# A change to a kernel

A Trainium2 kernel in raw Bass. Each change is traced through the code before it is run; then its result is given, and at the end why.

## The inputs

From the reference program:

~~~python
D_MODEL = 1024
BATCH = 1
SEQ = 256
DEPTH = 2
GRID_W = 64
CTX_LEN = 256
N_MIXERS = 4
N_MOD = 9
BLOCK_Q = 128
ROPE_BASE = 10000.0
EPS = 1e-6
NEG_INF = -1e30
D_FF = 2816
GQA_HEADS = 16
GQA_KV_HEADS = 4
GQA_HEAD_DIM = 64
GQA_WINDOW = 128
DIFF_HEADS = 8
DIFF_HEAD_DIM = 64
HGRN_HEADS = 8
HGRN_KEY_DIM = 128
HGRN_VAL_DIM = D_MODEL // HGRN_HEADS
HGRN_CHUNK = 64
MLA_HEADS = 16
MLA_Q_LORA = 256
MLA_KV_LORA = 256
MLA_NOPE = 64
MLA_ROPE = 32
MLA_V_DIM = 64
RET_HEADS = 4
RET_DK = 128
RET_DV = 128
RET_CHUNK = 128
RET_THETA = 10000.0
DIL_HEADS = 8
DIL_DH = 64
DIL_PATTERNS = ((128, 1), (512, 4), (2048, 16))
DIL_BLOCK = 128
ROPE_THETA = 500000.0
ROT_DIM = DIL_DH // 4
GLA_HEADS = 4
GLA_DK = (D_MODEL // 2) // GLA_HEADS
GLA_DV = D_MODEL // GLA_HEADS
GLA_LOWRANK = 16
GLA_TAU = 16.0
GLA_CHUNK = 64
FFN_HIDDEN = 2816
EVEN_IN = sum(EVEN_SIZES)
EVEN_MIX = RET_HEADS * RET_DV + DIL_HEADS * DIL_DH
GLA_IN = sum(GLA_SIZES)
GLA_MIX = GLA_HEADS * GLA_DV
def setup_inputs(seed=0):
    out = dict(first_inputs(seed))
    for name, value in second_inputs(seed + 1).items():
        if name != "x":
            out[name + "_2"] = value
    return out
def setup_inputs(seed=0):
    import zlib
    import numpy as np
    out = dict(_drawn_inputs(seed))
    spreads = {}
    factors = {'gqa_sinks': 8.0, 'diff_subln_w': 2.794, 'gla_b_a_2': 2.782}
    for name, (base, spread) in spreads.items():
        noise = np.random.default_rng([zlib.crc32(name.encode()), seed]).standard_normal(out[name].shape)
        drawn = base * np.exp(spread * noise) if base else spread * noise
        out[name] = jnp.asarray(drawn.astype(out[name].dtype))
    for name, factor in factors.items():
        out[name] = (out[name] * factor).astype(out[name].dtype)
    return out
~~~

## The kernel

This version passes the check below. Parts that the changes do not touch are left out, as marked.

~~~python
import math
from contextlib import ExitStack
import numpy as np
import concourse.bass as bass
from concourse import mybir
F32 = mybir.dt.float32
F32R = mybir.dt.float32r
U32 = mybir.dt.uint32
ACTF = mybir.ActivationFunctionType
ALU = mybir.AluOpType
AX = mybir.AxisListType
P = 128
S = 256
D = 1024
DT = D // P
FF = 2816
FT = FF // P
KH = FT // 2
NMOD = 9
EPS = 1e-6
NEG = -1e30
H_GQA, KV_GQA, HD = 16, 4, 64
H_DIFF = 8
LAMBDA_INIT = 0.8 - 0.6 * math.exp(-0.3 * 1)
H_RET, H_DIL = 4, 8
H_GLA, GLA_DV, GLA_C, GLA_R = 4, 256, 64, 16
ADA_FIRST = 20
ADA_TILES = NMOD * DT
def rope_rotation(dim, half, period):
    r = np.zeros((P, P), np.float32)
    for base in range(0, P, period):
        for block in range(0, dim, 2 * half):
            for j in range(half):
                lo, hi = base + block + j, base + block + half + j
                r[hi, lo] = -1.0
                r[lo, hi] = 1.0
    return r
def rope_angles(kind):
    pos = np.arange(S, dtype=np.float32)
    if kind == "axial":
# ... lines 41 to 43 left out
        return np.tile(ang, (1, 2)).T
# ... lines 45 to 51 left out
    return np.tile(one, (1, 2)).T
def constants():
    c = {}
    i, j = np.arange(S)[:, None], np.arange(S)[None, :]
    for kind in ("axial", "ret", "dil"):
# ... lines 57 to 83 left out
    c["gla_mask"] = np.tile(inside, (1, 2)).astype(np.uint32)
    return {k: np.ascontiguousarray(v.astype(v.dtype if v.dtype == np.uint32 else np.float32)) for k, v in c.items()}
COLS = {"norm_w": 48, "final_norm_w": 8, "ada_b": 144, "pre2": 16, "mix2": 16, "post2": 16, "final2": 8,
        "subln": 1, "sinks": 16}
COL_AT = dict(zip(COLS, np.cumsum([0] + list(COLS.values()))[:-1].tolist()))
N_COLS = sum(COLS.values())
class Gemm:
    def __init__(self, kind, iters, k, t, src, rhs=None, ready=None, dst=None, gate=None, hid0=0, i0=0, ada=None):
        self.kind, self.iters, self.k, self.t, self.src, self.rhs, self.ready = kind, iters, k, t, src, rhs, ready
        self.dst, self.gate, self.hid0, self.i0 = dst, gate, hid0, i0
        self.ada = ada
        if kind == "ada":
            self.order = [("a", b) for b in range(4)]
        elif ada is None:
            self.order = [("w", b) for b in range(4)]
        else:
            self.order = [(x, b) for b in range(4) for x in "wa"]
        self.n = len(self.order)
        self.p0 = self.e0 = self.r0 = self.a0 = 0
def build(nc, A):
    ctx = ExitStack()
    with ctx:
        def sem(name):
            return ctx.enter_context(nc.semaphore(name))
        def sb(name, shape, dt=F32, stack=ctx):
            return stack.enter_context(nc.sbuf_tensor(name, shape, dt))
        xT = sb("xT", [P, DT, 2 * S])
        XH = sb("XH", [P, DT, 2 * S], F32R)
        XL = sb("XL", [P, DT, 2 * S], F32R)
        raw = sb("raw", [P, 4, KH, P])
        WH = sb("WH", [P, 4, KH, P], F32R)
        WL = sb("WL", [P, 4, KH, P], F32R)
        mods = sb("mods", [P, 2 * ADA_TILES, 2])
        scaleA = sb("scaleA", [P, 2, 3, DT, 2])
        gates = sb("gates", [P, 2, 3, DT, 2])
        halves = sb("halves", [P, 2, DT])
        cols = sb("cols", [P, N_COLS])
        csil = sb("csil", [P, DT, 2])
        c4 = sb("c4", [P, DT, 4], F32R)
        ones_d = sb("ones_d", [P, P])
        ones_e = sb("ones_e", [P, P])
        ones_1 = sb("ones_1", [P, P])
        ident = sb("ident", [P, P])
        sq = sb("sq", [P, 2, 2 * S])
        rstd = sb("rstd", [P, 2 * S])
        tn = sb("tn", [P, 2, 2 * S])
        sg = sb("sg", [P, 2, 2 * S])
        hf = tn
        eps = sb("eps", [P, 1])
        token = sb("token", [P, 16])
        def arena(*specs):
            stack = ExitStack()
            got = [sb(n, s, d, stack) for n, s, d in specs]
            stack.close()
            return got
        HH, HL = arena(("HH", [P, FT, 2 * S], F32R), ("HL", [P, FT, 2 * S], F32R))
        att_tiles = lambda n: [(f"{n}_s", [P, 4, 512], F32), (f"{n}_p", [P, 2, 512], F32),
                               (f"{n}_pt", [P, 2, 512], F32), (f"{n}_small", [P, 64, 8], F32)]
        rope_t = lambda n: [(f"{n}_cos", [P, S], F32), (f"{n}_sin", [P, S], F32), (f"{n}_rot", [P, P], F32)]
        (g_proj, g_ks, g_vn, g_o, g_mask, g_swap, g_rt, g_nsink, g_cos, g_sin, g_rot, *g_att) = arena(
# ... lines 144 to 155 left out
         a_wr, a_wh, a_wl) = arena(
            ("a_proj", [P, 24, S], F32), ("a_vn", [P, 2, 1024], F32), ("a_kn", [P, 2, 512], F32),
            ("a_o", [P, 8, S], F32), ("a_la", [P, 2, 512], F32), ("a_zm", [P, 2, 512], F32),
            ("a_b", [P, 4, S], F32), ("a_el", [P, 4, S], F32),
            ("a_st", [P, 2, 3, S], F32), ("a_sm", [P, 2, S], F32), ("a_sum", [P, P], F32), ("a_mask", [P, S], U32),
            ("a_low", [GLA_R, S], F32), ("a_w2", [GLA_R, 512], F32), ("a_ba", [1, 512], F32),
            ("a_wr", [P, DT, P], F32), ("a_wh", [P, DT, P], F32R), ("a_wl", [P, DT, P], F32R))
        a_eb = a_zm[:, :, :].rearrange("p a (h n) -> p (a h) n", h=2)
        a_en = a_b
        bank = [ctx.enter_context(nc.psum_tensor(f"bank{i}", [P, 512], F32)) for i in range(8)]
        in_loaded = sem("in_loaded")
        raw_ready = [sem(f"raw_ready{b}") for b in range(4)]
        ada_half = sem("ada_half")
        ada_out = sem("ada_out")
        c_high, c_low = sem("c_high"), sem("c_low")
        csil_ready = sem("csil_ready")
        setup_done = sem("setup_done")
        h_done = sem("h_done")
        split_done = sem("split_done")
        piece_done = sem("piece_done")
        act_bank = sem("act_bank")
        dve_bank = sem("dve_bank")
        res_done = sem("res_done")
        hid_high = sem("hid_high")
        hid_low = sem("hid_low")
        sq_ready = sem("sq_ready")
        sq_sum = sem("sq_sum")
        n_root = sem("n_root")
        n_mul = sem("n_mul")
# ... lines 185 to 190 left out
        out_done = sem("out_done")
        def rows(w):
            return w.rearrange("(k p) n -> p k n", p=P)
        gemms = []
        state = {"p0": 0, "e0": 0, "r0": 0, "norms": 0, "hid": 0, "split": 0, "a0": 0}
        steps = []
        def add(g):
            g.p0, g.e0, g.r0, g.a0 = state["p0"], state["e0"], state["r0"], state["a0"]
            state["p0"] += g.n * g.iters
            if g.kind == "res":
                state["r0"] += (2 if g.k == KH else 4) * g.iters
            elif g.kind != "ada":
                state["e0"] += g.iters
            if g.ada is not None:
                state["a0"] += g.iters
            gemms.append(g)
            steps.append(("gemm", g))
            return g
        def x_in(k, t):
            return XH[:, k, 0:t], XL[:, k, 0:t]
        def hid_in(k, t):
            return HH[:, k, 0:t], HL[:, k, 0:t]
        def norm(t, weight, shift=None, mode="split"):
            n = dict(i=state["norms"], t=t, weight=weight, shift=shift, mode=mode, h0=state["split"],
                     last=gemms[-1] if gemms[-1].kind == "res" and steps[-1][0] != "norm" else None)
            state["norms"] += 1
            state["split"] += DT if mode == "split" else 0
            steps.append(("norm", n))
            return n
        def ada_norm(l, n, t):
            return norm(t, lambda k, half: scaleA[:, l, n, k, half:half + 1],
                        lambda k, half: mods[:, l * ADA_TILES + 3 * n * DT + k, half:half + 1])
        def plain_norm(name, l, mode="split"):
            at = COL_AT[name] + DT * l
            return norm(S, lambda k, half: cols[:, at + k:at + k + 1], None, mode)
        def ada_src(i, b, tile):
            layer = tile // ADA_TILES
            return rows(A["ada_w"][layer])[:, :, bass.ds(i * 512 + ((tile + b) * P - layer * ADA_TILES * P), P)]
        def ffn(n, t, gate, wg, wu, wd, ada=((KH, None),)):
            wg, wu, wd = rows(wg), rows(wu), rows(wd)
            ready, hid0, i0 = (lambda k: (n_low, n["h0"] + k + 1)), state["hid"], 0
            for iters, tile in ada:
                def src(i, kind, b, i0=i0, tile=tile):
                    if kind == "w":
                        return (wg, wu)[b % 2][:, :, bass.ds((i + i0) * 256 + b // 2 * P, P)]
                    return ada_src(i, b, tile)
                add(Gemm("up", iters, DT, t, src, x_in, ready, hid0=hid0, i0=i0, ada=tile))
                i0 += iters
            if ada[0][1] is not None:
                derive(ada[0][1], {ADA_FIRST: A1, A1: A2, A2: 2 * ADA_TILES}[ada[0][1]])
            add(Gemm("res", 4, KH, t, lambda i, _, b: wd[:, KH * (b % 2):KH * (b % 2) + KH, bass.ds(i * 256 + b // 2 * P, P)],
                     hid_in, lambda k: (hid_low, hid0 + k + 3), gate=gate))
            state["hid"] += FT
            steps.append(("ffn_end", None))
        def proj(n, w, iters, t, dst, col0=0):
            w = rows(w)
            return add(Gemm("proj", iters, DT, t, lambda i, _, b: w[:, :, bass.ds(i * 512 + (col0 + P * b), P)],
                            x_in, lambda k: (n_low, n["h0"] + k + 1), dst=dst))
        def out_proj(w, t, ready, gate):
            w = rows(w)
            return add(Gemm("res", 2, DT, t, lambda i, _, b: w[:, :, bass.ds(i * 512 + P * b, P)],
                            x_in, ready, gate=gate))
        gate1 = lambda l, n: (lambda d, half: gates[:, l, n, bass.ds(d, 1), half:half + 1].rearrange("p o h -> p (o h)"))
        gate2 = lambda n: (lambda d, half: halves[:, n, bass.ds(d, 1)])
        mix_out = [sem(f"mix_out{m}") for m in range(4)]
        dil_out = sem("dil_out")
        mix_ready = [lambda k: (mix_out[0], k + 1), lambda k: (mix_out[1], k + 1),
                     lambda k: (mix_out[2], k + 1) if k < 4 else (dil_out, k - 3), lambda k: (mix_out[3], k + 1)]
        def mixer(m, n, projs, w_out, t, gate):
            steps.append(("mix_start", m))
            for w, iters, tt, dst, col0 in projs:
                proj(n, w, iters, tt, dst, col0)
            steps.append(("mix", m))
            out_proj(w_out, t, mix_ready[m], gate)
        def derive(t0, t1):
            steps.append(("derive", (t0, t1)))
# ... lines 267 to 270 left out
        last = (2 * ADA_TILES - A2) // 4
# ... lines 272 to 296 left out
        def four_on(g, i, j, after):
            if j + 4 < g.n:
                return g, i, j + 4
            return (*after, j + 4 - g.n) if after else None
        following = {id(g): nxt for g, nxt in zip(gemms, gemms[1:] + [None])}
        def res_tile(g, i, b):
            return i * 2 + b // 2 if g.k == KH else i * 4 + b
        def x_ready(n, k):
            g = n["last"]
            return g.r0 + k + 3
# ... lines 307 to 319 left out
        def diff_jobs():
            jobs = []
            for h in range(H_DIFF):
                for t in range(2):
                    jobs.append(dict(
                        maps=[(d_q[64 * m:64 * m + 64, h, t * P:(t + 1) * P], d_kv[64 * m:64 * m + 64, h, :]) for m in range(2)],
                        nk=512, mask=d_zero[:, :].to_broadcast([P, 512]), head=None, v=[d_vn[:, j, h * P:(h + 1) * P] for j in range(4)],
                        o=h, t=t, c0=h * P, width=P, last=False))
            return jobs
        def dil_jobs():
            jobs = []
            for h in range(H_DIL):
                qb = 64 * (h % 2)
                for t in range(2):
                    jobs.append(dict(
                        maps=[(r_proj[qb:qb + 64, 16 + h // 2, t * P:(t + 1) * P], r_proj[qb:qb + 64, 20 + h // 2, :])],
                        nk=256, mask=r_dmask[:, t, :], head=None,
                        v=[r_vn[:, j, 512 + h * 64:512 + h * 64 + 64] for j in range(2)],
                        o=h // 2, t=t, c0=h * 64, width=64, last=(h % 2 == 1 and t == 1)))
            return jobs
        class Att:
            def __init__(self, name, jobs, tiles, cols_o, onat, sink=False, x0=0, out=None, squares=None):
                self.jobs, (self.s, self.p, self.pt, self.small) = jobs, tiles
                self.cols, self.sink, self.onat, self.x0, self.squares = cols_o, sink, onat, x0, squares
# ... lines 344 to 355 left out
            def logits(self, s, m=0):
                return self.s[:, (2 * (s % 2) + m) if len(self.jobs[s]["maps"]) == 2 else s % 4, 0:self.jobs[s]["nk"]]
# ... lines 358 to 394 left out
        def stat_of(h, b):
            if h.joined:
                return bank[b][:, 0:S].rearrange("p (o n) -> p o n", o=1).to_broadcast([P, 2, S])
            return bank[b][:, :].rearrange("p (e n) -> p e n", e=2)
        class HeadNorm:
            def __init__(self, name, data, chunks, joined, centre, gate, x0, out, scale=None):
                self.data, self.chunks, self.joined, self.centre = data, chunks, joined, centre
                self.gate, self.x0, self.out, self.scale = gate, x0, out, scale
                self.mean = sem(f"{name}_mean")
                self.centred = sem(f"{name}_centred")
                self.squared = sem(f"{name}_squared")
                self.var = sem(f"{name}_var")
                self.root = sem(f"{name}_root")
                self.gated = sem(f"{name}_gated")
                self.high = sem(f"{name}_high")
                self.sig = sem(f"{name}_sig")
# ... lines 411 to 419 left out
        for kind, what in steps:
# ... lines 421 to 431 left out
        for m in range(4):
            total += 16 * len(consts[m])
            tables_at[m] = total
        turn_before_mix = {0: 2, 1: 5, 2: 8, 3: 11}
        block = ctx.enter_context(nc.Block())
        @block.sync
        def _(sp):
            for g in gemms:
                def load(i):
                    for j, (kind, b) in enumerate(g.order):
                        if g.p0 > 0 or not isinstance(i, int):
                            sp.wait_ge(split_done, i * g.n + (g.p0 + j - 3))
                        sp.dma_start(raw[:, j % 4, 0:g.k, :], g.src(i, kind, b)).then_inc(raw_ready[j % 4], 16)
                load(0)
                with sp.Fori(1, g.iters) as i:
                    load(i)
        @block.gpsimd
        def _(pool):
            pool.dma_start(cols[:, :], A["cols"]).then_inc(in_loaded, 16)
            pool.dma_start(csil[:, :, :], A["c_cols"]).then_inc(in_loaded, 16)
            pool.dma_start(ident[:, :], A["ident"]).then_inc(in_loaded, 16)
            pool.dma_start(xT[:, :, :], A["xT"].rearrange("(k p) n -> p k n", p=P)).then_inc(in_loaded, 16)
            def load_tables(m):
                pool.wait_ge(arena_free, turn_before_mix[m])
                for dst, name in consts[m]:
                    if name is None:
                        pool.wait_ge(gs["zero"], 1)
                        pool.dma_start(a_wr[:, :, 0:GLA_R], rows(A["gla_w_in_2"][0])[:, :, 3072:3072 + GLA_R]).then_inc(tables, 16)
                    else:
                        src = A[name]
                        d = dst[tuple([slice(None)] * len(dst.shape))]
                        pool.dma_start(d, src).then_inc(tables, 16)
            for kind, what in steps:
                if kind == "mix_start":
                    load_tables(what)
            pool.wait_ge(tables, tables_at[3])
        @block.tensor
        def _(pe):
            pe.wait_ge(setup_done, 1)
            pe.wait_ge(c_high, 1)
            pe.wait_ge(c_low, 1)
            def ada_piece(g, i, j, b):
                pe.wait_ge(split_done, i * g.n + (g.p0 + j + 1))
                if b == 0 and (g.a0 > 0 or not isinstance(i, int)):
                    pe.wait_ge(ada_out, i + g.a0)
                for k in range(DT):
                    nc.tensor.matmul(bank[7][:, 4 * b:4 * b + 4], WH[:, j % 4, k, :], c4[:, k, :], start=(k == 0), stop=False)
                    last = nc.tensor.matmul(bank[7][:, 4 * b:4 * b + 4], WL[:, j % 4, k, :], c4[:, k, :],
                                            start=False, stop=(k == DT - 1))
                last.then_inc(piece_done, 1)
            def piece(g, i, j, b, first):
                a = b % 2
                pe.wait_ge(split_done, i * g.n + (g.p0 + j + 1))
                down = g.k == KH
                if g.kind == "res":
                    out = bank[4 + (b // 2 if down else b % 2)]
                    if not down or a == 0:
                        r = g.r0 + (2 * i + b // 2 if down else 4 * i + b)
                        pe.wait_ge(res_done, r + 1)
                else:
                    out = bank[b]
                    pe.wait_ge(dve_bank if a else act_bank, 2 * (g.e0 + i) + (1 + b // 2))
                for k in range(g.k):
                    kk = k + (KH * a if down else 0)
                    if first and (b < 2 if down else b == 0):
                        pe.wait_ge(*g.ready(kk))
                    high, low = g.rhs(kk, g.t)
                    start = k == 0 and (a == 0 or not down)
                    stop = k == g.k - 1 and (a == 1 or not down)
                    o = out[:, 0:g.t]
                    nc.tensor.matmul(o, WH[:, j % 4, k, :], high, start=start, stop=False)
                    nc.tensor.matmul(o, WH[:, j % 4, k, :], low, start=False, stop=False)
                    last = nc.tensor.matmul(o, WL[:, j % 4, k, :], high, start=False, stop=stop)
                last.then_inc(piece_done, 1)
            def gemm(g):
                def turn(i, first):
                    for j, (kind, b) in enumerate(g.order):
                        if kind == "w":
                            piece(g, i, j, b, first)
                        else:
                            ada_piece(g, i, j, b)
                turn(0, True)
                with pe.Fori(1, g.iters) as i:
                    turn(i, False)
            def norm_sums(n):
                for k in range(DT):
                    pe.wait_ge(sq_ready, DT * n["i"] + k + 1)
                    nc.tensor.matmul(bank[6][:, 0:n["t"]], ones_d[:, :], sq[:, k % 2, 0:n["t"]], start=(k == 0),
                                     stop=(k == DT - 1)).then_inc(sq_sum, 1)
            def banks_free(g):
                pe.wait_ge(act_bank, 2 * (g.e0 + g.iters) + 2)
                pe.wait_ge(dve_bank, 2 * (g.e0 + g.iters) + 2)
                pe.wait_ge(res_done, g.r0 + 2)
            def rotate(m):
                for n, (src, tile, rot, _, _) in enumerate(ropes[m]):
                    if n >= 4:
                        pe.wait_ge(rot_read[m], n - 3)
                    nc.tensor.matmul(bank[n % 4][:, 0:S], rot[:, :], src[:, tile, 0:S], start=True,
                                     stop=True).then_inc(rot_done[m], 1)
            def turn_v(m):
                for n, (blocks, _) in enumerate(v_groups(m)):
                    if n >= 2:
                        pe.wait_ge(v_stored[m], n - 1)
                    for j, blk in enumerate(blocks):
                        last = nc.tensor.transpose(bank[6 + n % 2][:, j * P:(j + 1) * P], blk, ident[:, :])
                    last.then_inc(v_turned[m], 1)
            def attention(a):
                jobs, n = a.jobs, len(a.jobs)
                for s in range(n + 5):
                    if s < n:
# ... lines 542 to 544 left out
                        for m, (q, k) in enumerate(j["maps"]):
                            nc.tensor.matmul(bank[2 * (s % 2) + m][:, 0:j["nk"]], q, k, start=True,
                                             stop=True).then_inc(a.scores, 1)
                    if 2 <= s < n + 2:
                        j = jobs[s - 2]
# ... lines 550 to 578 left out
            def head_norm(h):
                w = S if h.joined else 2 * S
                def stat(c, src, b, done):
                    if h.joined:
                        for e in range(2):
                            last = nc.tensor.matmul(bank[b][:, 0:S], ones_e[:, :], src[:, e, :], start=(e == 0), stop=(e == 1))
                    else:
                        last = nc.tensor.matmul(bank[b][:, 0:w], ones_e[:, :], src, start=True, stop=True)
                    last.then_inc(done, 1)
# ... lines 588 to 597 left out
            def mix0():
                pe.wait_ge(tables, tables_at[0])
                banks_free(last_proj[0])
                rotate(0)
                turn_v(0)
                for i in range(2):
                    pe.wait_ge(roped[0], i + 1)
                    nc.tensor.matmul(bank[4 + i][:, :], g_swap[:, :], g_proj[:, 8 + i, :], start=True, stop=True).then_inc(kswap, 1)
                pe.wait_ge(kswap_stored, 2)
                pe.wait_ge(v_stored[0], 2)
                pe.wait_ge(roped[0], len(ropes[0]))
                attention(gqa)
            def mix1():
                pe.wait_ge(tables, tables_at[1])
                banks_free(last_proj[1])
                pe.wait_ge(lam_prod, 1)
                nc.tensor.matmul(bank[4][:, 0:2], ones_1[0:64, :], d_lw[0:64, 8:10], start=True, stop=True).then_inc(lam_sum, 1)
                rotate(1)
                turn_v(1)
# ... lines 617 to 627 left out
            def mix2():
# ... lines 629 to 634 left out
                for h in range(H_RET):
# ... lines 636 to 638 left out
                    nc.tensor.matmul(bank[h % 2][:, 0:256], k[:, 0:P], q[:, 0:256], start=True, stop=True)
                    nc.tensor.matmul(bank[h % 2][:, 256:384], k[:, P:256], q[:, P:256], start=True, stop=True).then_inc(ret_scores, 1)
                    pe.wait_ge(ret_masked, h + 1)
                    if h >= 2:
# ... lines 643 to 645 left out
                    nc.tensor.matmul(o[:, P:256], r_vn[:, 1, h * P:(h + 1) * P], r_sm[:, h % 2, 256:384], start=False,
                                     stop=True).then_inc(ret_o, 1)
                pe.wait_ge(mix_in[2], H_RET)
                head_norm(hn[2])
                pe.wait_ge(hn[2].gated, 2)
                attention(dil)
            def mix3():
# ... lines 653 to 661 left out
                for t in range(2):
                    nc.tensor.matmul(bank[t][:, :], a_low[:, t * P:(t + 1) * P], a_w2[:, :], start=True, stop=False)
                    nc.tensor.matmul(bank[t][:, :], ones_1[0:1, :], a_ba[:, :], start=False, stop=True).then_inc(gs["z"], 1)
                turn_v(3)
                pe.wait_ge(gs["la"], 1)
# ... lines 667 to 679 left out
                for h in range(H_GLA):
# ... lines 681 to 691 left out
                    for n in range(3):
                        b0 = (n % 2) * 64
                        nc.tensor.matmul(bank[2 + n][:, 0:256], a_kn[b0:b0 + 64, n // 2, h * P:(h + 1) * P],
                                         a_vn[b0:b0 + 64, n // 2, h * 256:(h + 1) * 256], start=True, stop=True).then_inc(gs["kv"], 1)
                    pe.wait_ge(gs["sm"], h + 1)
                    pe.wait_ge(gs["st"], 3 * h + 3)
# ... lines 698 to 721 left out
        def _(act):
            count = [0]
            def link(ins):
                count[0] += 1
                ins.then_inc(act_self, 1)
                act.wait_ge(act_self, count[0])
# ... lines 728 to 730 left out
            act.wait_ge(csil_ready, 1)
            nc.scalar.activation(c4[:, :, 0:2], csil[:, :, :], ACTF.Copy).then_inc(c_high, 1)
            def high(g, i, j):
                q, b = i * g.n + (g.p0 + j), j % 4
                act.wait_ge(raw_ready[b], i * (4 * g.n) + (g.p0 // 4 + j // 4 + 1) * 16)
                if g.p0 + j > 3 or not isinstance(i, int) or i > 0:
                    act.wait_ge(piece_done, q - 3)
                nc.scalar.activation(WH[:, b, 0:g.k, :], raw[:, b, 0:g.k, :], ACTF.Copy).then_inc(h_done, 1)
            for b in range(4):
                high(gemms[0], 0, b)
            def body(g, i, after):
                q = i * g.n + g.p0
                t = g.t
                for j, (kind, b) in enumerate(g.order):
# ... lines 745 to 748 left out
                    if g.kind == "up" and b % 2 == 0:
                        act.wait_ge(piece_done, q + (j + 1))
                        nc.scalar.activation(sg[:, b // 2, 0:t], bank[b][:, 0:t], ACTF.Silu).then_inc(act_bank, 1)
                    if g.kind == "proj" and b % 2 == 0:
                        act.wait_ge(piece_done, q + (j + 1))
                        nc.scalar.activation(g.dst[:, bass.ds(i * 4 + b, 1), 0:t], bank[b][:, 0:t].rearrange("p (o n) -> p o n", o=1),
                                             ACTF.Copy).then_inc(act_bank, 1)
                    if g.kind == "up" and b == 2:
                        hidden(g, i, 0)
                    if four_on(g, i, j, after):
                        high(*four_on(g, i, j, after))
                    if g.kind == "up" and b == 3:
                        hidden(g, i, 1)
            def hidden(g, i, half):
                f = i * 2 + (2 * g.i0 + half)
                act.wait_ge(dve_bank, 2 * (g.e0 + i) + (3 + half))
                nc.scalar.activation(HH[:, bass.ds(f, 1), 0:g.t], hf[:, half:half + 1, 0:g.t], ACTF.Copy).then_inc(hid_high, 1)
            def gemm(g):
                if g.kind == "up":
                    act.wait_ge(arena_free, turn[0])
                if g.kind == "proj":
                    act.wait_ge(arena_free, turn[0])
                with act.Fori(0, g.iters - 1) as i:
                    body(g, i, (g, i + 1))
                nxt = following[id(g)]
                body(g, g.iters - 1, (nxt, 0) if nxt else None)
            def norm_act(n):
                t = n["t"]
                for k in range(DT):
                    if n["last"]:
                        act.wait_ge(res_done, x_ready(n, k))
                    if k == 0 and not n["last"] and n["i"] > 0:
                        act.wait_ge(n_mul, DT * n["i"])
                    if k >= 2 or n["i"] > 0:
                        act.wait_ge(sq_sum, DT * n["i"] + k - 1)
                    nc.scalar.activation(sq[:, k % 2, 0:t], xT[:, k, 0:t], ACTF.Square).then_inc(sq_ready, 1)
                act.wait_ge(sq_sum, DT * n["i"] + DT)
                nc.scalar.activation(rstd[:, 0:t], bank[6][:, 0:t], ACTF.Sqrt, bias=eps[:, 0:1]).then_inc(n_root, 1)
                if n["mode"] != "split":
                    return
                for k in range(DT):
                    act.wait_ge(n_mul, DT * n["i"] + k + 1)
                    if n["shift"]:
                        for half in range(t // S):
                            cs = slice(half * S, half * S + S)
                            last = nc.scalar.activation(XH[:, k, cs], tn[:, k % 2, cs], ACTF.Identity, bias=n["shift"](k, half))
                    else:
                        last = nc.scalar.activation(XH[:, k, 0:t], tn[:, k % 2, 0:t], ACTF.Copy)
                    last.then_inc(n_high, 1)
            def store_v(m):
                for n, (_, dst) in enumerate(v_groups(m)):
                    act.wait_ge(v_turned[m], n + 1)
                    nc.scalar.activation(dst, bank[6 + n % 2][:, :].rearrange("p (g n) -> p g n", g=4), ACTF.Copy).then_inc(v_stored[m], 1)
# ... lines 802 to 830 left out
            def head_norm(h):
                for c in range(h.chunks):
# ... lines 833 to 839 left out
                    if h.gate:
# ... lines 841 to 843 left out
                        nc.scalar.activation(sg[:, c % 2, :].rearrange("p (e n) -> p e n", e=2),
                                             src[:, t0 + 2 * c:t0 + 2 * c + 2, :], ACTF.Silu).then_inc(h.sig, 1)
                    act.wait_ge(h.var, c + 1)
                    nc.scalar.activation(tn[:, c % 2, :].rearrange("p (e n) -> p e n", e=2), stat_of(h, 2 + c % 2), ACTF.Sqrt,
                                         bias=eps[:, 0:1]).then_inc(h.root, 1)
                    act.wait_ge(h.gated, c + 1)
                    nc.scalar.activation(XH[:, h.x0 + 2 * c:h.x0 + 2 * c + 2, 0:S], h.data[:, 2 * c:2 * c + 2, :],
                                         ACTF.Copy).then_inc(h.high, 1)
            def mix0():
                act.wait_ge(act_bank, 2 * (last_proj[0].e0 + last_proj[0].iters) + 2)
                store_v(0)
                for i in range(2):
                    act.wait_ge(kswap, i + 1)
                    nc.scalar.activation(g_ks[:, i, :], bank[4 + i][:, :], ACTF.Copy).then_inc(kswap_stored, 1)
                attention(gqa)
            def mix1():
                act.wait_ge(lam_sum, 1)
                nc.scalar.activation(d_lw[:, 10:12], bank[4][:, 0:2], ACTF.Exp).then_inc(lam_exp, 1)
                store_v(1)
                attention(dif)
                act.wait_ge(dif.squared, len(dif.jobs))
                nc.scalar.activation(d_ss[:, :], d_ss[:, :], ACTF.Sqrt, scale=1.0 / P, bias=eps[:, 0:1]).then_inc(dif_root, 1)
                for i in range(4):
                    act.wait_ge(dif_turned, i + 1)
                    nc.scalar.activation(XH[:, 2 * i:2 * i + 2, 0:S], bank[i][:, :].rearrange("p (e n) -> p e n", e=2), ACTF.Copy,
                                         scale=d_lw[:, 0:1]).then_inc(dif_high, 1)
            def mix2():
                store_v(2)
                for h in range(H_RET):
                    act.wait_ge(ret_o, h + 1)
                    nc.scalar.activation(r_o[:, h, :], bank[2 + h % 2][:, 0:256], ACTF.Copy).then_inc(mix_in[2], 1)
                head_norm(hn[2])
                attention(dil)
            def mix3():
# ... lines 878 to 881 left out
                link(nc.scalar.activation(a_la[:, :, :], a_la[:, :, :], ACTF.Exp))
                nc.scalar.activation(a_la[:, :, :], a_la[:, :, :], ACTF.Ln, bias=ones_1[:, 0:1]).then_inc(gs["ln"], 1)
                act.wait_ge(gs["bs"], 1)
                nc.scalar.activation(a_eb[:, :, :], a_b[:, :, :], ACTF.Exp).then_inc(gs["eb"], 1)
# ... lines 886 to 899 left out
            for kind, what in steps:
# ... lines 901 to 904 left out
                elif kind == "mix":
                    mixes[what]()
                    turn[0] += 1
                elif kind == "ffn_end":
                    turn[0] += 1
            act.wait_ge(n_mul, DT * state["norms"])
            act.dma_start(A["out"].rearrange("(k p) n -> p k n", p=P), xT[:, :, 0:S]).then_inc(out_done, 16)
            act.wait_ge(out_done, 16)
        @block.vector
        def _(dve):
            count = [0]
            def link(ins):
                count[0] += 1
                ins.then_inc(dve_self, 1)
                dve.wait_ge(dve_self, count[0])
            turns = [0]
            def release():
                turns[0] += 1
                nc.vector.memset(token[:, turns[0]:turns[0] + 1], 0.0).then_inc(arena_free, 1)
            nc.vector.memset(ones_d[:, :], 1.0 / D)
            nc.vector.memset(ones_1[:, :], 1.0)
            nc.vector.memset(eps[:, :], EPS).then_inc(hid_low, 2)
            nc.vector.memset(ones_e[:, :], 1.0 / P).then_inc(setup_done, 1)
            nc.vector.memset(halves[:, 0, :], 0.5).then_inc(dve_bank, 2)
            nc.vector.memset(halves[:, 1, :], 1.0).then_inc(res_done, 2)
            nc.vector.memset(token[:, 0:1], 0.0).then_inc(act_bank, 2)
            def low(g, i, j):
                b = j % 4
                dve.wait_ge(h_done, i * g.n + (g.p0 + j + 1))
                nc.vector.tensor_tensor(WL[:, b, 0:g.k, :], raw[:, b, 0:g.k, :], WH[:, b, 0:g.k, :].bitcast(F32),
                                        ALU.subtract).then_inc(split_done, 1)
            ab = COL_AT["ada_b"]
            def ada_store(g, i):
                tile, turn = i * 4 + g.ada, i + (g.a0 + 1)
                dve.wait_ge(piece_done, i * g.n + (g.p0 + g.n))
                sums = bank[7][:, 0:16].rearrange("p (n o) -> p n o", o=4)
                bias = cols[:, bass.ds(tile + ab, 4)].rearrange("p (n o) -> p n o", o=1).to_broadcast([P, 4, 2])
                m = mods[:, bass.ds(tile, 4), :]
                nc.vector.tensor_tensor(m, sums[:, :, 0:2], bias, ALU.add).then_inc(ada_half, 1)
                dve.wait_ge(ada_half, turn)
                nc.vector.tensor_tensor(m, m, sums[:, :, 2:4], ALU.add).then_inc(ada_out, 1)
            def derive(t0, t1):
                dve.wait_ge(ada_out, t1 // 4)
                for l in range(2):
                    for n in range(3):
                        m0 = l * ADA_TILES + 3 * n * DT
                        if t0 < m0 + 2 * DT <= t1:
                            w0 = COL_AT["norm_w"] + (3 * l + n) * DT
                            w = cols[:, w0:w0 + DT].rearrange("p (n o) -> p n o", o=1).to_broadcast([P, DT, 2])
                            link(nc.vector.scalar_tensor_tensor(out=scaleA[:, l, n], in0=mods[:, m0 + DT:m0 + 2 * DT, :], scalar=1.0,
                                                                in1=w, op0=ALU.add, op1=ALU.mult))
                        if t0 < m0 + 3 * DT <= t1:
                            link(nc.vector.tensor_scalar(gates[:, l, n], mods[:, m0 + 2 * DT:m0 + 3 * DT, :],
                                                         1.0 if n == 1 else 0.5, None, ALU.mult))
            dve.wait_ge(in_loaded, 64)
            dve.wait_ge(c_high, 1)
            nc.vector.tensor_tensor(c4[:, :, 2:4], csil[:, :, :], c4[:, :, 0:2].bitcast(F32), ALU.subtract).then_inc(c_low, 1)
            release()
            for b in range(4):
                low(gemms[0], 0, b)
            def body(g, i, after):
                q, t = i * g.n + g.p0, g.t
                down = g.k == KH
                for j, (kind, b) in enumerate(g.order):
                    if kind == "a":
                        if four_on(g, i, j, after):
                            low(*four_on(g, i, j, after))
                        if b == 3:
                            ada_store(g, i)
                        continue
                    if g.kind == "up":
                        half = b // 2
                        if b % 2:
                            dve.wait_ge(piece_done, q + (j + 1))
                            dve.wait_ge(act_bank, 2 * (g.e0 + i) + (3 + half))
                            dve.wait_ge(hid_low, i * 2 + (g.hid0 + 2 * g.i0 + half + 1))
                            nc.vector.tensor_tensor(hf[:, half, 0:t], sg[:, half, 0:t], bank[b][:, 0:t], ALU.mult).then_inc(dve_bank, 1)
                    if g.kind == "proj" and b % 2:
                        dve.wait_ge(piece_done, q + (j + 1))
                        nc.vector.tensor_copy(g.dst[:, bass.ds(i * 4 + b, 1), 0:t],
                                              bank[b][:, 0:t].rearrange("p (o n) -> p o n", o=1)).then_inc(dve_bank, 1)
                    if g.kind == "res" and (b % 2 or not down):
                        dve.wait_ge(piece_done, q + (j + 1))
                        d = res_tile(g, i, b)
                        src = bank[4 + (b // 2 if down else b % 2)]
                        for half in range(t // S):
                            cs = slice(half * S, half * S + S)
                            x = xT[:, bass.ds(d, 1), cs]
                            last = nc.vector.scalar_tensor_tensor(
                                out=x, in0=src[:, cs].rearrange("p (o n) -> p o n", o=1), scalar=g.gate(d, half), in1=x,
                                op0=ALU.mult, op1=ALU.add)
                        last.then_inc(res_done, 1)
                    if g.kind == "up" and b == 2:
                        hidden_low(g, i, 0)
                    if four_on(g, i, j, after):
                        low(*four_on(g, i, j, after))
                    if g.kind == "up" and b == 3:
                        hidden_low(g, i, 1)
            def hidden_low(g, i, half):
                f = i * 2 + (2 * g.i0 + half)
                dve.wait_ge(hid_high, g.hid0 + f + 1)
                nc.vector.tensor_tensor(HL[:, bass.ds(f, 1), 0:g.t], hf[:, half:half + 1, 0:g.t],
                                        HH[:, bass.ds(f, 1), 0:g.t].bitcast(F32), ALU.subtract).then_inc(hid_low, 1)
            def gemm(g):
                with dve.Fori(0, g.iters - 1) as i:
                    body(g, i, (g, i + 1))
                nxt = following[id(g)]
                body(g, g.iters - 1, (nxt, 0) if nxt else None)
            def norm_dve(n):
                t, i0 = n["t"], DT * n["i"]
                dve.wait_ge(n_root, n["i"] + 1)
                link(nc.vector.reciprocal(rstd[:, 0:t], rstd[:, 0:t]))
                def scaled(k):
                    if n["mode"] == "split" and k >= 2:
                        dve.wait_ge(n_low, n["h0"] + k - 1)
                    for half in range(t // S):
                        cs = slice(half * S, half * S + S)
                        dst = tn[:, k % 2, cs] if n["mode"] == "split" else xT[:, k, cs]
                        last = nc.vector.scalar_tensor_tensor(out=dst, in0=xT[:, k, cs], scalar=n["weight"](k, half),
                                                              in1=rstd[:, cs], op0=ALU.mult, op1=ALU.mult)
                    last.then_inc(n_mul, 1)
                def rest(k):
                    dve.wait_ge(n_high, n["h0"] + k + 1)
                    if n["shift"]:
                        for half in range(t // S):
                            cs = slice(half * S, half * S + S)
                            last = nc.vector.scalar_tensor_tensor(
                                out=XL[:, k, cs], in0=tn[:, k % 2, cs], scalar=n["shift"](k, half),
                                in1=XH[:, k, cs].bitcast(F32), op0=ALU.add, op1=ALU.subtract)
                    else:
                        last = nc.vector.tensor_tensor(XL[:, k, 0:t], tn[:, k % 2, 0:t], XH[:, k, 0:t].bitcast(F32), ALU.subtract)
                    last.then_inc(n_low, 1)
# ... lines 1037 to 1045 left out
            def rotate(m):
                tmp = rope_tmp[m]
                dve.wait_ge(tables, tables_at[m])
                for n, (src, tile, _, cos, sin) in enumerate(ropes[m]):
                    dve.wait_ge(rot_done[m], n + 1)
                    x = src[:, tile, 0:S]
                    if n >= 2:
                        dve.wait_ge(roped[m], n - 1)
                    nc.vector.tensor_tensor(tmp[:, n % 2, :], bank[n % 4][:, 0:S], sin[:, :], ALU.mult).then_inc(rot_read[m], 1)
                    link(nc.vector.tensor_tensor(x, x, cos[:, :], ALU.mult))
                    nc.vector.tensor_tensor(x, x, tmp[:, n % 2, :], ALU.add).then_inc(roped[m], 1)
            def attention(a):
                jobs, n = a.jobs, len(a.jobs)
                for s in range(n + 7):
                    if 1 <= s <= n:
# ... lines 1061 to 1066 left out
                        else:
# ... lines 1068 to 1071 left out
                            nc.vector.scalar_tensor_tensor(out=a.p[:, (s - 1) % 2, 0:nk], in0=a.logits(s - 1, 1), scalar=sm[:, 5:6],
                                                           in1=a.logits(s - 1, 0), op0=ALU.mult, op1=ALU.add).then_inc(a.norm, 1)
                    if 4 <= s < n + 4:
                        j, sm = jobs[s - 4], a.small[:, s - 4, :]
# ... lines 1076 to 1120 left out
            def mix0():
                c = COL_AT["sinks"]
                rotate(0)
                link(nc.vector.tensor_scalar(g_nsink[:, :], cols[:, c:c + 16], -1.0, None, ALU.mult))
                attention(gqa)
# ... lines 1126 to 1148 left out
            def mix2():
                rotate(2)
                for h in range(H_RET):
                    dve.wait_ge(ret_scores, h + 1)
                    if h >= 2:
                        dve.wait_ge(ret_o, h - 1)
                    nc.vector.tensor_tensor(r_sm[:, h % 2, :], bank[h % 2][:, 0:384], r_mask[:, h, :], ALU.mult).then_inc(ret_masked, 1)
                head_norm(hn[2])
                attention(dil)
            def mix3():
# ... lines 1159 to 1186 left out
                for h in range(H_GLA):
# ... lines 1188 to 1191 left out
                    for n in range(3):
# ... lines 1193 to 1195 left out
                        else:
                            dve.wait_ge(gs["st"], 3 * h + n)
                            c0 = n * GLA_C + GLA_C - 1
                            nc.vector.scalar_tensor_tensor(out=a_st[:, h % 2, n, :], in0=a_st[:, h % 2, n - 1, :],
                                                           scalar=a_eb[:, h, c0:c0 + 1], in1=bank[2 + n][:, 0:256],
                                                           op0=ALU.mult, op1=ALU.add).then_inc(gs["st"], 1)
                head_norm(hn[3])
            mixes = [mix0, mix1, mix2, mix3]
# ... lines 1204 to 1217 left out
_FIXED = ["ffn_w_gate", "ffn_w_up", "ffn_w_down", "gqa_w_in", "gqa_w_out", "diff_w_in", "diff_w_out", "ada_w",
          "ffn_pre_w_gate_2", "ffn_pre_w_up_2", "ffn_pre_w_down_2", "ab_w_in_2", "ab_w_out_2", "gla_w_in_2", "gla_w_out_2",
          "ffn_post_w_gate_2", "ffn_post_w_up_2", "ffn_post_w_down_2"]
def kernel(**inputs):
    import concourse.bacc as bacc
    from concourse.bass_utils import run_bass_kernel_spmd as run
    def col(a):
        return np.asarray(a).reshape(-1, P).T
# ... lines 1226 to 1238 left out
    A = {n: nc.dram_tensor(f"in_{n}", a.shape, mybir.dt.from_np(a.dtype), kind="ExternalInput").ap() for n, a in arrays.items()}
    A["out"] = nc.dram_tensor("out_T", (D, S), F32, kind="ExternalOutput").ap()
# ... lines 1241 to 1244 left out
~~~

## The check

Each version is built for the chip and then run in the instruction-level simulator with its race detector on. The run must end, and the outputs must be finite and agree with the reference within bounds. A version can fail by a data race, a semaphore race, a deadlock, NaN or inf, wrong values, a read of memory that it has not written, or a refusal by the build. The simulator fills memory that was never written with NaN and refuses most reads of bytes that still belong to an earlier tile.

## Change 1, to the kernel above

~~~diff
--- before.py
+++ after.py
@@ -97,7 +97,7 @@
         elif ada is None:
             self.order = [("w", b) for b in range(4)]
         else:
-            self.order = [(x, b) for b in range(4) for x in "wa"]
+            self.order = [(x, b) for b in range(4) for x in "aw"]
         self.n = len(self.order)
         self.p0 = self.e0 = self.r0 = self.a0 = 0
 def build(nc, A):
@@ -128,6 +128,8 @@
         rstd = sb("rstd", [P, 2 * S])
         tn = sb("tn", [P, 2, 2 * S])
         sg = sb("sg", [P, 2, 2 * S])
+        fold = sb("fold", [4, 2])
+        sums = sq[0:4, 0, :]
         hf = tn
         eps = sb("eps", [P, 1])
         token = sb("token", [P, 16])
@@ -165,10 +167,12 @@
         bank = [ctx.enter_context(nc.psum_tensor(f"bank{i}", [P, 512], F32)) for i in range(8)]
         in_loaded = sem("in_loaded")
         raw_ready = [sem(f"raw_ready{b}") for b in range(4)]
-        ada_half = sem("ada_half")
+        ada_rows = sem("ada_rows")
+        ada_turned = sem("ada_turned")
         ada_out = sem("ada_out")
         c_high, c_low = sem("c_high"), sem("c_low")
         csil_ready = sem("csil_ready")
+        fold_ready = sem("fold_ready")
         setup_done = sem("setup_done")
         h_done = sem("h_done")
         split_done = sem("split_done")
@@ -206,6 +210,8 @@
             gemms.append(g)
             steps.append(("gemm", g))
             return g
+        def wide(weights, slot):
+            return weights[:, slot, 0:DT, :].rearrange("p (k c) n -> p k (c n)", k=2)
         def x_in(k, t):
             return XH[:, k, 0:t], XL[:, k, 0:t]
         def hid_in(k, t):
@@ -225,7 +231,7 @@
             return norm(S, lambda k, half: cols[:, at + k:at + k + 1], None, mode)
         def ada_src(i, b, tile):
             layer = tile // ADA_TILES
-            return rows(A["ada_w"][layer])[:, :, bass.ds(i * 512 + ((tile + b) * P - layer * ADA_TILES * P), P)]
+            return rows(A["ada_w"][layer])[:, 2 * b:2 * b + 2, bass.ds(i * 512 + (tile * P - layer * ADA_TILES * P), 512)]
         def ffn(n, t, gate, wg, wu, wd, ada=((KH, None),)):
             wg, wu, wd = rows(wg), rows(wu), rows(wd)
             ready, hid0, i0 = (lambda k: (n_low, n["h0"] + k + 1)), state["hid"], 0
@@ -441,7 +447,7 @@
                     for j, (kind, b) in enumerate(g.order):
                         if g.p0 > 0 or not isinstance(i, int):
                             sp.wait_ge(split_done, i * g.n + (g.p0 + j - 3))
-                        sp.dma_start(raw[:, j % 4, 0:g.k, :], g.src(i, kind, b)).then_inc(raw_ready[j % 4], 16)
+                        sp.dma_start(raw[:, j % 4, 0:g.k, :] if kind == "w" else wide(raw, j % 4), g.src(i, kind, b)).then_inc(raw_ready[j % 4], 16)
                 load(0)
                 with sp.Fori(1, g.iters) as i:
                     load(i)
@@ -470,15 +476,23 @@
             pe.wait_ge(setup_done, 1)
             pe.wait_ge(c_high, 1)
             pe.wait_ge(c_low, 1)
+            pe.wait_ge(fold_ready, 1)
             def ada_piece(g, i, j, b):
                 pe.wait_ge(split_done, i * g.n + (g.p0 + j + 1))
                 if b == 0 and (g.a0 > 0 or not isinstance(i, int)):
+                    pe.wait_ge(ada_rows, i + g.a0)
+                for k in range(2):
+                    c = c4[:, 2 * b + k, :]
+                    nc.tensor.matmul(bank[7][0:4, :], c, wide(WH, j % 4)[:, k, :], start=(b == 0 and k == 0), stop=False)
+                    last = nc.tensor.matmul(bank[7][0:4, :], c, wide(WL, j % 4)[:, k, :], start=False, stop=(b == 3 and k == 1))
+                last.then_inc(piece_done, 1)
+            def ada_turn(g, i):
+                pe.wait_ge(ada_rows, i + (g.a0 + 1))
+                if g.a0 > 0 or not isinstance(i, int):
                     pe.wait_ge(ada_out, i + g.a0)
-                for k in range(DT):
-                    nc.tensor.matmul(bank[7][:, 4 * b:4 * b + 4], WH[:, j % 4, k, :], c4[:, k, :], start=(k == 0), stop=False)
-                    last = nc.tensor.matmul(bank[7][:, 4 * b:4 * b + 4], WL[:, j % 4, k, :], c4[:, k, :],
-                                            start=False, stop=(k == DT - 1))
-                last.then_inc(piece_done, 1)
+                for c in range(4):
+                    last = nc.tensor.matmul(bank[5][:, 2 * c:2 * c + 2], sums[:, c * P:(c + 1) * P], fold[:, :], start=True, stop=True)
+                last.then_inc(ada_turned, 1)
             def piece(g, i, j, b, first):
                 a = b % 2
                 pe.wait_ge(split_done, i * g.n + (g.p0 + j + 1))
@@ -510,6 +524,8 @@
                             piece(g, i, j, b, first)
                         else:
                             ada_piece(g, i, j, b)
+                    if g.ada is not None:
+                        ada_turn(g, i)
                 turn(0, True)
                 with pe.Fori(1, g.iters) as i:
                     turn(i, False)
@@ -777,6 +793,8 @@
                 for k in range(DT):
                     if n["last"]:
                         act.wait_ge(res_done, x_ready(n, k))
+                    if k == 0 and n["i"] == 0:
+                        act.wait_ge(ada_out, ADA_FIRST // 4)
                     if k == 0 and not n["last"] and n["i"] > 0:
                         act.wait_ge(n_mul, DT * n["i"])
                     if k >= 2 or n["i"] > 0:
@@ -934,15 +952,15 @@
                 nc.vector.tensor_tensor(WL[:, b, 0:g.k, :], raw[:, b, 0:g.k, :], WH[:, b, 0:g.k, :].bitcast(F32),
                                         ALU.subtract).then_inc(split_done, 1)
             ab = COL_AT["ada_b"]
+            def ada_copy(g, i, j):
+                dve.wait_ge(piece_done, i * g.n + (g.p0 + j + 1))
+                nc.vector.tensor_copy(sums[:, :], bank[7][0:4, :]).then_inc(ada_rows, 1)
             def ada_store(g, i):
-                tile, turn = i * 4 + g.ada, i + (g.a0 + 1)
-                dve.wait_ge(piece_done, i * g.n + (g.p0 + g.n))
-                sums = bank[7][:, 0:16].rearrange("p (n o) -> p n o", o=4)
+                tile = i * 4 + g.ada
+                dve.wait_ge(ada_turned, i + (g.a0 + 1))
                 bias = cols[:, bass.ds(tile + ab, 4)].rearrange("p (n o) -> p n o", o=1).to_broadcast([P, 4, 2])
-                m = mods[:, bass.ds(tile, 4), :]
-                nc.vector.tensor_tensor(m, sums[:, :, 0:2], bias, ALU.add).then_inc(ada_half, 1)
-                dve.wait_ge(ada_half, turn)
-                nc.vector.tensor_tensor(m, m, sums[:, :, 2:4], ALU.add).then_inc(ada_out, 1)
+                nc.vector.tensor_tensor(mods[:, bass.ds(tile, 4), :], bank[5][:, 0:8].rearrange("p (n o) -> p n o", o=2),
+                                        bias, ALU.add).then_inc(ada_out, 1)
             def derive(t0, t1):
                 dve.wait_ge(ada_out, t1 // 4)
                 for l in range(2):
@@ -959,6 +977,7 @@
             dve.wait_ge(in_loaded, 64)
             dve.wait_ge(c_high, 1)
             nc.vector.tensor_tensor(c4[:, :, 2:4], csil[:, :, :], c4[:, :, 0:2].bitcast(F32), ALU.subtract).then_inc(c_low, 1)
+            nc.vector.tensor_tensor(fold[:, :], ident[0:4, 0:2], ident[0:4, 2:4], ALU.add).then_inc(fold_ready, 1)
             release()
             for b in range(4):
                 low(gemms[0], 0, b)
@@ -967,10 +986,10 @@
                 down = g.k == KH
                 for j, (kind, b) in enumerate(g.order):
                     if kind == "a":
+                        if b == 3:
+                            ada_copy(g, i, j)
                         if four_on(g, i, j, after):
                             low(*four_on(g, i, j, after))
-                        if b == 3:
-                            ada_store(g, i)
                         continue
                     if g.kind == "up":
                         half = b // 2
@@ -1000,6 +1019,8 @@
                         low(*four_on(g, i, j, after))
                     if g.kind == "up" and b == 3:
                         hidden_low(g, i, 1)
+                if g.ada is not None:
+                    ada_store(g, i)
             def hidden_low(g, i, half):
                 f = i * 2 + (2 * g.i0 + half)
                 dve.wait_ge(hid_high, g.hid0 + f + 1)
~~~

### Trace

1. The diff, in order.
- `Gemm.order` for fused gemms becomes a,w pairs (j even is "a").
- New SBUF `fold` [4,2]; `sums` is a view of `sq[0:4, 0, :]`.
- Semaphores: `ada_half` goes; `ada_rows`, `ada_turned`, `fold_ready` come.
- `wide` views slot bytes as [P,2,512]; `ada_src` takes two k rows by 512 columns; the SP load uses `wide` for "a".
- PE: `ada_piece` accumulates in `bank[7][0:4, :]` over four pieces; `ada_turn` writes `bank[5][:, 0:8]`, once after each turn.
- ACT: norm 0 waits `ada_out` for 5.
- DVE: `ada_copy` moves bank 7 to `sums`; `ada_store` adds bank 5 and bias into `mods`; `fold` is built; `ada_copy` precedes the `low` call; `ada_store` moves to the end of `body`.

2. Shapes. `raw[:, slot, 0:8, :]` is 8*128 contiguous elements; with k=2, c=4 this gives [P,2,512]. The source is `[:, 2b:2b+2, 512 columns]`, the same shape. Over b=0..3 all eight k rows are covered. The stationary operand `c4[:, 2b+k, :]` is [128,4], the moving one [128,512], the output [4,512], one full bank. The split code covers `0:g.k`, with `add(Gemm("up", iters, DT, ...))`, so all 1024 elements are split. Legal.

3. Accumulation in bank 7: start only at b=0,k=0, stop at b=3,k=1. The "w" pieces between them write banks 0 to 3, so no other `first_mm` clears bank 7's bits. Rows 0,1 hold W times high(c), rows 2,3 W times low(c). `fold` = ident[0:4,0:2]+ident[0:4,2:4], which sums rows 0+2 and 1+3. The product `sums.T @ fold` is [128,2] per 128 columns. Values are right. The four starts on bank 5 each complete alone in disjoint columns, so the cleared bits harm nothing.

4. First reads. `fold` reads `ident` after `dve.wait_ge(in_loaded, 64)`, which is all four loads; PE waits `fold_ready`. `sums` is written by `ada_copy` before `ada_turn`, by `ada_rows >= i+a0+1`. Closed.

5. Deadlock in a fused turn, n=8? DVE at j=6 waits `piece_done` p0+7. PE piece 6 needs `split_done` p0+7, whose `low` was issued at DVE j=2. PE pieces 1,3,5 need bank waits from the prior turn (`2*(e0+i)+1` or `+2`). Piece 7 needs the `low` issued at j=3. `ada_turn` then needs `ada_rows` (given at j=6) and the prior `ada_out`. DVE meets `ada_turned` at the body's end. In the pure ada gemm, n=4, `ada_copy` at j=3 waits piece 4, with its splits already done. Every wait points backwards.

6. Does the next turn overwrite bank 7 or `sums` early? `ada_piece` b=0 waits `ada_rows >= i+a0`, with a0=0,i=1 needing 1. The next `ada_copy` follows DVE's own wait on `ada_turned` for the previous turn, so PE's read of `sums` has finished. Good.

7. `sums` against `sq`. Norm 0 waits `ada_out >= 5`, and `ADA_FIRST`=20 is five turns, so the transpose matmuls are finished. Before a later ffn, ACT's squares were consumed by PE `norm_sums`, before the ada pieces in PE order, and matmuls complete in program order. After the ffn, the norm waits `res_done` of the res gemm, whose pieces follow `ada_turn` on PE. `sq` is safe.

8. Bank 5 before `ada_turn`: its other users are res gemms and mixers. An ffn's norm has already waited on the earlier residual reads, and PE's sums wait on that norm. Successive turns are held by `ada_out >= i+a0`. That side closes.

9. Bank 5 after the last `ada_turn`: can the res gemm overwrite before `ada_store` reads? The ranges are `A2`-dependent and some call lines are left out. The numbers fit 20 → 64 → 108 → 144, as (144-20)/4=31 turns = 11+11+9. `ada[0][1]` goes through a map of three starts, and the default tuple is one segment of KH=11. So at least the fused ffns filling 11 turns have an "up" gemm with ada directly followed by the "res" gemm.
PE in the res gemm, i=0: b=0 and b=1 go to bank 4; b=2 has `out = bank[4 + b // 2]` = bank 5 over all its columns used.
Its waits: `res_done >= g.r0 + 0 + 1 + 1` = r0+2. The initial memset gives 2 and earlier residuals gave r0, so this holds long before the up gemm.

10. Remaining waits before that write. `split_done` for res pieces j=0..3: the `low` calls are made at j=4..7 of the last up body via `four_on`, all before `ada_store`. `g.ready(kk)` is `hid_low >= hid0+k+3`; for kk=21 it is hid0+24 = 2+hid0+22, reached by `hidden_low(g, i, 1)`, at j=7 and also before `ada_store`. `ada_turn` waits `ada_rows` of this turn and `ada_out` of the previous one. No PE wait in these lines needs the final `ada_out`.
The DVE tail is thus `low`(res j=3), `hidden_low`, `ada_store` reading `bank[5][:, 0:8]`. PE may pass `hid_low`, finish b=0 and b=1 and start b=2 without any signal from that read.

11. Does something transitive close it? Res j=4 needs a `low` issued in the res body, after `ada_store`, but that is piece b=0 of i=1, too late. `derive` waits `ada_out` only on DVE. ACT does not relay it: `high` for pieces 0..3 waits on `piece_done`. Before the change ada used bank 7 alone, which the res gemm never touches. The new bank lacks the guard. The pieces on bank 4 take 66 matmuls, so a typical schedule has the read done first, and values would likely be right; that is time, not order. The Trainium skill's PSUM page asks for a semaphore guard by bank and quadrant, which is absent here.

12. In an ffn whose last segment has no ada, later pieces' `dve_bank` waits lie after `ada_store` on DVE, so that case closes. The first fused ffns remain.

13. Weighing: arithmetic, shapes, bank 7, `sums` and progress hold. One fault remains: PE's write of bank 5 in the first down turn against DVE's `ada_store` read from the final fused up turn, unordered by any semaphore. The forecast is a data race on PSUM.

Verdict before the run: it fails with a data race (chance of passing: 10 in 100).

### Result

The version failed with a data race.

~~~text
PsumBankConflict: PSUM bank conflict (core 0): PE WRITE(bank5) and the earlier DVE READ(bank5) both use PSUM bank 5, partitions 0-31, and nothing orders them: the earlier instruction is DVE instruction #232 and engine PE is only synchronized with DVE instructions through #231.
Prior Instruction I-13935 : DVE TensorTensor wait:S[ada_turned]>=16 out=[dt.float32@mods_set+120:[[288, 128], [1, 8]]] in=[dt.float32@bank5_set:[[512, 128], [1, 8]], dt.float32@cols_set+116:[[273, 128], [1, 4], [0, 2]]] op=AluOpType.add  update:S[ada_out]++1
Current Instruction I-1863 :  PE Matmult wait:S[res_done]>=2 out=[dt.float32@bank5_set:[[512, 128], [1, 512]]] in=[dt.float32r@HH_set:[[11264, 128], [1, 512]], dt.float32r@WH_set+2816:[[5632, 128], [1, 128]]] start_tensor_calc=True stop_tensor_calc=False tile_size=(128, 128) tile_position=(0, 0) 
~~~

## Trying a fix

Steps 9 to 11 found it. DVE #232, at `ada_turned` >= 16, is `ada_store` of the first fused ffn's last turn (5+11); its `ada_out` increment is unawaited. The Matmult at `res_done` >= 2 is the down gemm's first bank 5 write; #231 is the preceding `hidden_low`.

~~~diff
--- before.py
+++ after.py
@@ -530,4 +530,6 @@
                 with pe.Fori(1, g.iters) as i:
                     turn(i, False)
+                if g.ada is not None:
+                    pe.wait_ge(ada_out, g.a0 + g.iters)
             def norm_sums(n):
                 for k in range(DT):
~~~

PE now leaves each gemm with `ada` only after its last `ada_store` has read bank 5, so the down gemm cannot overtake it. The count is 5, then 16, and DVE reaches it without any later PE piece, so no deadlock is expected. Later `ada_out` increments follow this wait through PE. The remaining risk is a second fault in left-out lines, such as mixer uses of `sq` or bank 7. Chance of passing: 87 in 100.

The patched version passed the check.

The pass confirms that PE's wait on the last `ada_out` cures the fault; the patched version was not run on a chip. It orders more than the fault needs: the b=0 and b=1 pieces on bank 4 now wait too, though only b=2 needs to. The same wait before b=2 in `piece` would be narrower; it was not run. "its `ada_out` increment is unawaited" holds only for PE before that write: `derive` awaits it on DVE.

## Why change 1 failed

The rule comes from the message: two engines on one bank and the same partitions (the message names 0-31, one quadrant) need an order between them. Before the change, the next fused gemm's first write to bank 7 waited for `ada_out`, the increment of the read itself.

On a chip, TensorE writing while VectorE reads one bank and quadrant raises `PSUM_COLLISION` and can corrupt the read, so harm is possible whenever they overlap (not run).

The trace in hindsight. The forecast was right, and steps 9 to 11 decided it.

Step 11 overstates the slack: "The pieces on bank 4 take 66 matmuls, so a typical schedule has the read done first". The read did come first in this run, since the message names "the earlier DVE READ(bank5)", but the 66 matmuls are not the margin. The total 2 × 11 × 3 = 66 is right, but b=1, kk=21 waits for the final `hid_low` (hid0+24). Only the 3 matmuls of that k stand between that signal and b=2, while DVE goes straight on to `ada_store`. The turn split in step 9 rests partly on left-out calls; the result supports its first 11 turns.

To carry over. When a result moves to a PSUM bank that another phase also uses, check that the next phase's first write to that bank and quadrant is ordered after the read of the result, such as by a wait for an increment on that read or on a later compute instruction of its engine, or by a chain of waits that leads back to one. A wait satisfied by the instruction just before the read is not enough.
